# A change to a kernel

A Trainium2 kernel in Tile for eight cores. Each change is traced through the code before it is run; then its result is given, and at the end why.

## The inputs

From the reference program:

~~~python
D_MODEL = 1024
BATCH = 1
SEQ = 512
DEPTH = 1
N_HEADS = 8
HEAD_DIM = 64
ATT_WIDTH = N_HEADS * HEAD_DIM
LRU_WIDTH = 1024
LRU_BLOCKS = 8
LRU_BLOCK_DIM = LRU_WIDTH // LRU_BLOCKS
LRU_C = 8.0
CONV_WIDTH = 4
IN_PROJ = 3 * ATT_WIDTH + 2 * LRU_WIDTH
PL_DIM = 256
N_EXPERTS = 32
TOP_K = 4
D_EXPERT = 1024
SWIGLU_LIMIT = 7.0
SWIGLU_ALPHA = 1.702
Q_BLOCK = 128
MOE_BLOCK = 128
EPS = 1e-6
kernel_name = "hybrid_stickbreak_rglru_moe_block"
~~~

The reference program's inputs, by name, type and shape, before any split over the cores:

~~~text
x: bfloat16 [1, 512, 1024]
p: bfloat16 [1, 1, 512, 256]
norm_mix_g: bfloat16 [1, 1024]
w_in: bfloat16 [1, 1024, 3584]
conv_w: bfloat16 [1, 4, 1024]
conv_b: bfloat16 [1, 1024]
lru_wa: bfloat16 [1, 8, 128, 128]
lru_ba: bfloat16 [1, 1024]
lru_wx: bfloat16 [1, 8, 128, 128]
lru_bx: bfloat16 [1, 1024]
lru_lambda: bfloat16 [1, 1024]
w_att_out: bfloat16 [1, 512, 1024]
w_lru_out: bfloat16 [1, 1024, 1024]
w_merge: bfloat16 [1, 1024, 2048]
b_merge: bfloat16 [1, 2048]
w_out: bfloat16 [1, 1024, 1024]
norm_moe_g: bfloat16 [1, 1024]
w_router: bfloat16 [1, 1024, 32]
b_router: bfloat16 [1, 32]
w_gate_up: bfloat16 [1, 32, 1024, 2048]
b_gate_up: bfloat16 [1, 32, 2048]
w_down: bfloat16 [1, 32, 1024, 1024]
b_down: bfloat16 [1, 32, 1024]
norm_pl_g: bfloat16 [1, 1024]
w_pl_gate: bfloat16 [1, 1024, 1024]
b_pl_gate: bfloat16 [1, 1024]
w_pl_proj: bfloat16 [1, 256, 1024]
norm_pl_post_g: bfloat16 [1, 1024]
norm_final_g: bfloat16 [1024]
~~~

## The kernel

This version passes the check below.

~~~python
import contextlib
import concourse.bass as bass
import concourse.tile as tile
from concourse import mybir
ALL = ("core_a", "core_b", "hbm")
F16 = mybir.dt.float16
F32 = mybir.dt.float32
I32 = mybir.dt.int32
BF = mybir.dt.bfloat16
ACT = mybir.ActivationFunctionType
ALU = mybir.AluOpType
ENG = mybir.EngineType
P = 128
S = 512
D = 1024
CAP = 128
EPS = 1e-6
GROUPS = [list(range(8))]
NW = 11
def input_shard_spec():
    return {
        "conv_w": (None, None, ALL),
        "conv_b": (None, ALL),
        "lru_wa": (None, ALL, None, None),
        "lru_ba": (None, ALL),
        "lru_wx": (None, ALL, None, None),
        "lru_bx": (None, ALL),
        "lru_lambda": (None, ALL),
        "w_out": (None, ALL, None),
        "w_gate_up": (None, ALL, None, None),
        "b_gate_up": (None, ALL, None),
        "w_down": (None, ALL, None, None),
        "b_down": (None, ALL, None),
        "p": (None, None, ALL, None),
    }
def kernel(tc: tile.TileContext, ins: dict, outs: list) -> None:
    nc = tc.nc
    pid = nc.partition_id()
    ins = {k: h[tuple(slice(None) for _ in h.shape)] for k, h in ins.items()}
    outs = [h[tuple(slice(None) for _ in h.shape)] for h in outs]
    v, a, g, t = nc.vector, nc.scalar, nc.gpsimd, nc.tensor
    def all_gather(out_ap, in_ap, pattern, sizes=None):
        with tc.collective(replica_groups=GROUPS, shared_outs=[out_ap], sems=1) as cc:
            (recv,) = cc.sems
            inc = cc.remote_dma_broadcast_einops(out_ap, in_ap, remote_sem=recv, repeat=pattern, sizes=sizes)
            cc.wait_inc(recv, inc, acquire=[out_ap])
    def token_reduce_scatter(out, src, produce, parts):
        w = 4 // parts
        for i in range(parts):
            produce(range(w * i, w * i + w))
            o, x = out[16 * w * i:16 * w * (i + 1), :], src[:, w * i:w * i + w, :]
            with tc.collective(replica_groups=GROUPS, shared_outs=[o], shared_ins=[x], sems=1) as cc:
                inc = cc.remote_dma_broadcast_einops(o, x, remote_sem=cc.sems[0], reduce="R (S p) n f -> S (n p) f", op=ALU.add, sizes={"n": w})
                cc.wait_inc(cc.sems[0], inc, acquire=[o], acquire_for_writing=[x])
    with contextlib.ExitStack() as stack:
        const = stack.enter_context(tc.sbuf_pool(name="const", bufs=1))
        wexp = stack.enter_context(tc.sbuf_pool(name="wexp", bufs=1))
        ps = stack.enter_context(tc.psum_pool(name="ps", bufs=1))
        late = stack.enter_context(tc.sbuf_pool(name="late", bufs=1))
        pre_cm = tc.sbuf_pool(name="pre", bufs=1)
        pre = pre_cm.__enter__()
        def bank(dt=F32):
            return ps.tile([P, 2048 // mybir.dt.size(dt)], dt, tag="bank", bufs=8, name="bank")
        def warm(rhs, lhsT, n):
            o = bank()
            for _ in range(n):
                t.matmul(o[0:lhsT.shape[1], :], lhsT, rhs, start=True, stop=True)
        def after(*prior):
            st = contextlib.ExitStack()
            for p in prior:
                st.enter_context(tc.issue_after(p.ins))
            return st
        def act_tables(name, *prior):
            with after(*prior):
                return a.preload_act_table_set(name)
        chunks = [0]
        def chunk(shape=(P, 8, 512), dt=BF, name="w"):
            if name == "w":
                chunks[0] += 1
            if name.startswith("x") or NW < chunks[0] <= NW + 3:
                w = wexp.tile(list(shape), dt, tag="w3", bufs=3, name=name)
                return w
            return wexp.tile(list(shape), dt, tag="w", bufs=NW, name=name)
        xt = chunk((P, 4, D), BF, "xt")
        xr = ins["x"][0].rearrange("(n p) f -> p n f", p=P)
        for n in range(4):
            nc.sync.dma_start(out=xt[:, n, :], in_=xr[:, n, :])
        xs = chunk((P, 4, D), F16, "xs")
        xT = chunk((P, 8, S), F16, "xT")
        vr1 = pre.tile([18, P], BF, name="vr1")
        vr2 = pre.tile([112, P], BF, name="vr2")
        nc.sync.dma_start(out=vr1[0:8, :], in_=ins["norm_mix_g"][0].rearrange("(r c) -> r c", c=P))
        nc.scalar.dma_start(out=vr1[8:12, :], in_=ins["conv_w"][0])
        nc.scalar.dma_start(out=vr1[12:13, :], in_=ins["conv_b"])
        nc.scalar.dma_start(out=vr1[13:14, :], in_=ins["lru_ba"])
        bm = ins["b_merge"].rearrange("o (t r c) -> (o t) r c", t=2, c=P)
        nc.gpsimd.dma_start(out=vr1[14:15, :], in_=ins["lru_bx"])
        nc.gpsimd.dma_start(out=vr1[15:16, :], in_=ins["lru_lambda"])
        nc.gpsimd.dma_start(out=vr1[16:18, :], in_=bm[:, bass.ds(pid, 1), :].rearrange("t r c -> t (r c)"))
        ident = const.tile([P, P], F16, name="ident")
        identb = const.tile([P, P], BF, name="identb")
        ones = const.tile([P, P], F16, name="ones")
        negones = const.tile([P, P], F16, name="negones")
        negtri = const.tile([P, P], F16, name="negtri")
        trist = const.tile([P, P], F16, name="trist")
        iota1 = const.tile([P, CAP], F16, name="iota1")
        iota_f = const.tile([P, CAP], F32, name="iota_f")
        kc = const.tile([P, 4], F32, name="kc")
        g.memset(ones[:], 1.0)
        g.memset(kc[:, 0:1], -0.5)
        g.memset(kc[:, 1:2], 1e-18)
        g.affine_select(out=ident[:], in_=ones[:], compare_op=ALU.is_equal, fill=0.0, base=0, pattern=[[-1, P]], channel_multiplier=1)
        v.tensor_copy(identb[:], ident[:])
        mhalf = kc[:, 0:1]
        zt = const.tile([P, 512], F16, name="zt")
        v.memset(zt[:], 0.0)
        warm(zt[:], zt[:, 0:P], 15)
        win = ins["w_in"][0].rearrange("(k p) c -> p k c", p=P)
        wmg = ins["w_merge"][0].rearrange("(k p) c -> p k c", p=P)
        Wu = pre.tile([P, 8, P], BF, name="Wu")
        Wqk = pre.tile([P, 8, P], BF, name="Wqk")
        Wv = pre.tile([P, 8, 64], BF, name="Wv")
        Wg = pre.tile([P, 8, P], BF, name="Wg")
        Wma = pre.tile([P, 8, P], BF, name="Wma")
        Wml = pre.tile([P, 8, P], BF, name="Wml")
        Wa = pre.tile([P, P], BF, name="Wa")
        Wx = pre.tile([P, P], BF, name="Wx")
        Wao = pre.tile([P, 4, P], BF, name="Wao")
        Wlo = pre.tile([P, 8, P], BF, name="Wlo")
        Wo = pre.tile([P, D], BF, name="Wo")
        nc.sync.dma_start(out=Wu[:], in_=win[:, :, bass.ds(pid * 128 + 1536, 128)])
        nc.sync.dma_start(out=Wqk[:, :, 0:64], in_=win[:, :, bass.ds(pid * 64, 64)])
        nc.sync.dma_start(out=Wqk[:, :, 64:128], in_=win[:, :, bass.ds(pid * 64 + 512, 64)])
        nc.sync.dma_start(out=Wa[:], in_=ins["lru_wa"][0, 0])
        nc.sync.dma_start(out=Wx[:], in_=ins["lru_wx"][0, 0])
        nc.sync.dma_start(out=Wg[:], in_=win[:, :, bass.ds(pid * 128 + 2560, 128)])
        nc.sync.dma_start(out=Wv[:], in_=win[:, :, bass.ds(pid * 64 + 1024, 64)])
        nc.sync.dma_start(out=Wma[:], in_=wmg[:, :, bass.ds(pid * 128, 128)])
        nc.sync.dma_start(out=Wml[:], in_=wmg[:, :, bass.ds(pid * 128 + 1024, 128)])
        V = late.tile([P, 130], F32, name="V")
        vps = bank(BF)
        t.transpose(vps[:, 0:18], vr1[:], identb[0:18, 0:18])
        v.tensor_copy(V[:, 0:18], vps[:, 0:18])
        HB = late.tile([P, 4], F32, name="HB")
        v.tensor_scalar(HB[:, 0:2], V[:, 13:15], 0.5, None, ALU.mult)
        v.tensor_scalar(HB[:, 2:4], V[:, 16:18], 0.5, None, ALU.mult)
        ssq = pre.tile([P, 4], F32, name="ssq")
        rst = pre.tile([P, 4], F32, name="rst")
        tps = [bank(F16) for _ in range(4)]
        for n in range(4):
            if n % 2:
                a.activation(xs[:, n, :], xt[:, n, :], ACT.Square, accum_out=ssq[:, n:n + 1])
            else:
                v.scalar_tensor_tensor(xs[:, n, :], xt[:, n, :], 1.0, xt[:, n, :], ALU.mult, ALU.mult, accum_out=ssq[:, n:n + 1])
            v.tensor_scalar(rst[:, n:n + 1], ssq[:, n:n + 1], 1.0 / D, EPS, ALU.mult, ALU.add)
            lastpow = g.tensor_tensor(rst[:, n:n + 1], rst[:, n:n + 1], mhalf, ALU.pow)
            v.tensor_scalar(xs[:, n, :], xt[:, n, :], rst[:, n:n + 1], None, ALU.mult)
            for k in range(8):
                t.transpose(tps[k // 2][:, (k % 2) * 512 + n * P:(k % 2) * 512 + (n + 1) * P], xs[:, n, k * P:(k + 1) * P], ident[:])
        c2 = late.tile([P, 2], F32, name="c2")
        a.activation(c2[:, 1:2], V[:, 15:16], ACT.Softplus, scale=-1.0)
        v.tensor_scalar(c2[:, 0:1], c2[:, 1:2], 4.0, None, ALU.mult)
        v.tensor_scalar(c2[:, 1:2], c2[:, 1:2], -4.0, None, ALU.mult)
        for k in range(8):
            src = tps[k // 2][:, (k % 2) * 512:(k % 2) * 512 + 512]
            if k % 2:
                a.activation(xT[:, k, :], src, ACT.Copy, scale=V[:, k:k + 1])
            else:
                v.tensor_scalar(xT[:, k, :], src, V[:, k:k + 1], None, ALU.mult)
        wao = ins["w_att_out"][0].rearrange("(R m p) c -> R p m c", R=8, p=16)
        wlo = ins["w_lru_out"][0].rearrange("(R m p) c -> R p m c", R=8, p=16)
        xown = late.tile([64, D], BF, name="xown")
        wr = late.tile([P, 8, 32], BF, name="wr")
        brt = late.tile([64, 32], BF, name="brt")
        bpg = late.tile([1, D], BF, name="bpg")
        pt = late.tile([64, 256], BF, name="pt")
        gfin = late.tile([64, D], BF, name="gfin")
        plg = late.tile([64, D], F16, name="plg")
        fs = late.tile([64, 12], F32, name="fs")
        with tc.issue_after(lastpow.ins):
            for m in range(8):
                nc.gpsimd.dma_start(out=Wlo[:, m, :], in_=wlo[:, :, m, bass.ds(pid * 128, 128)])
            for m in range(4):
                nc.gpsimd.dma_start(out=Wao[:, m, :], in_=wao[:, :, m, bass.ds(pid * 128, 128)])
        g.memset(negones[:], -1.0)
        g.affine_select(out=negtri[:], in_=negones[:], compare_op=ALU.is_ge, fill=0.0, base=0, pattern=[[-1, P]], channel_multiplier=1)
        g.affine_select(out=trist[:], in_=ones[:], compare_op=ALU.is_gt, fill=0.0, base=0, pattern=[[1, P]], channel_multiplier=-1)
        g.iota(iota_f[:], pattern=[[1, CAP]], base=1, channel_multiplier=0, allow_small_or_imprecise_dtypes=True)
        g.tensor_copy(iota1[:], iota_f[:])
        nc.sync.dma_start(out=Wo[:], in_=ins["w_out"][0])
        gt = late.tile([P, 8, CAP], F16, name="gt")
        ut = late.tile([P, 8, CAP], F16, name="ut")
        yTs = [late.tile([P, 8, CAP], F16, name=f"yT{i}") for i in range(2)]
        for w in (gt, ut, *yTs):
            g.memset(w[:], 0.0)
        own = pre.tile([64, 3 * S], F16, name="own")
        gat = late.tile([P, 4, 3 * S], F16, name="gat", tag="gat")
        e2r = late.tile([64, D], F16, name="e2r")
        pay = late.tile([64, 1056], F16, name="pay")
        X = late.tile([P, 4, 3 * S], F16, name="X", tag="gat")
        Wgu = {}
        Wdn = {}
        held = {}
        def load_half(h):
            n, u = h // 2, h % 2
            e, part = n // 6, n % 6
            if u == 0:
                held[n] = chunk()
            w = held[n]
            k = slice(4 * u, 4 * u + 4)
            if 9 <= h < 32:
                dep = own[0:1, 2 * S - 1:3 * S:S] if h < 15 else (e2[0:1, 3, 511:1023:511] if h < 20 else pay[0:1, 1054:1056])
                g.tensor_copy(w[0:1, 0, u * 256:u * 256 + 2] if part < 4 else w[0:1, 4 * u, 0:2], dep)
            if part < 4:
                src = ins["w_gate_up"][0, e].rearrange("(k p) (u c) -> p k u c", p=P, u=2)[:, :, u, part * 256:(part + 1) * 256]
                nc.sync.dma_start(out=w[:, :, u * 256:(u + 1) * 256], in_=src)
                Wgu[e, part] = w
            else:
                hf = part - 4
                src = ins["w_down"][0, e].rearrange("(k p) c -> p k c", p=P)[:, k, hf * 512:(hf + 1) * 512]
                nc.sync.dma_start(out=w[:, k, :], in_=src)
                Wdn[e, hf] = w
        for h in range(6):
            load_half(h)
        nc.sync.dma_start(out=vr2[0:8, :], in_=ins["norm_moe_g"][0].rearrange("(r c) -> r c", c=P))
        nc.sync.dma_start(out=vr2[8:16, :], in_=ins["norm_pl_g"][0].rearrange("(r c) -> r c", c=P))
        nc.sync.dma_start(out=vr2[80:112, :], in_=ins["b_down"][0].rearrange("e (j c) -> (e j) c", c=P))
        nc.sync.dma_start(out=vr2[16:80, :], in_=ins["b_gate_up"][0].rearrange("e (j c) -> (e j) c", c=P))
        nc.sync.dma_start(out=xown[:], in_=ins["x"][0, bass.ds(pid * 64, 64), :])
        nc.sync.dma_start(out=wr[:], in_=ins["w_router"][0].rearrange("(k p) e -> p k e", p=P))
        nc.sync.dma_start(out=brt[:], in_=ins["b_router"].to_broadcast([64, 32]))
        nc.sync.dma_start(out=bpg[:], in_=ins["b_pl_gate"])
        nc.sync.dma_start(out=pt[:], in_=ins["p"][0, 0])
        nc.sync.dma_start(out=gfin[:], in_=ins["norm_final_g"].unsqueeze(0).to_broadcast([64, D]))
        for h in range(6, 9):
            load_half(h)
        def load_rest(lo, hi):
            for h in range(lo, hi):
                load_half(h)
        def proj(W):
            o = bank()
            for k in range(8):
                t.matmul(o[:], W[:, k, :], xT[:, k, :], start=(k == 0), stop=(k == 7))
            return o
        pu = proj(Wu)
        uc = pre.tile([P, S], F32, name="uc", tag="uca2")
        uch = pre.tile([P, S], F16, name="uch")
        v.tensor_scalar(uc[:], pu[:], V[:, 11:12], V[:, 12:13], ALU.mult, ALU.add)
        for j in range(2):
            sft = 3 - j
            v.scalar_tensor_tensor(uc[:, sft:S], pu[:, 0:S - sft], V[:, 8 + j:9 + j], uc[:, sft:S], ALU.mult, ALU.add)
        v.scalar_tensor_tensor(uch[:, 1:S], pu[:, 0:S - 1], V[:, 10:11], uc[:, 1:S], ALU.mult, ALU.add)
        v.tensor_copy(uch[:, 0:1], uc[:, 0:1])
        pqk = proj(Wqk)
        qT = pre.tile([64, S], F16, name="qT")
        kT = pre.tile([64, S], F16, name="kT")
        a.activation(qT[:], pqk[0:64, :], ACT.Copy, scale=0.125)
        a.copy(kT[:], pqk[64:128, :])
        sps = []
        for b in range(4):
            w = S - b * P
            pz = bank()
            t.matmul(pz[:, 0:w], kT[:, b * P:(b + 1) * P], qT[:, b * P:S], start=True, stop=True)
            sp = pre.tile([P, w], F16, name=f"sp{b}")
            last_sp = a.activation(sp[:], pz[:, 0:w], ACT.Softplus)
            v.tensor_tensor(sp[:, 0:P], sp[:, 0:P], trist[:], ALU.mult)
            sps.append(sp)
        prr = bank()
        t.matmul(prr[:], Wa[:], uch[:], start=True, stop=True)
        pii = bank()
        t.matmul(pii[:], Wx[:], uch[:], start=True, stop=True)
        pg = proj(Wg)
        tr = pre.tile([P, S], F32, name="tr")
        ti = pre.tile([P, S], F16, name="ti")
        tT = pre.tile([P, S], F32, name="tT")
        gl = pre.tile([P, S], F16, name="gl")
        at = pre.tile([P, S], F32, name="at")
        a2 = pre.tile([P, S], F32, name="a2", tag="uca2")
        hs = tr
        pre1 = act_tables("gelu_apprx_tanh_and_others", last_sp)
        with after(pre1):
            th = [a.activation(tr[:], prr[:], ACT.Tanh, bias=HB[:, 0:1], scale=0.5),
                  a.activation(tT[:], tr[:], ACT.Tanh, bias=c2[:, 0:1], scale=c2[:, 0:1]),
                  a.activation(ti[:], pii[:], ACT.Tanh, bias=HB[:, 1:2], scale=0.5),
                  a.activation(gl[:], pg[:], ACT.Gelu_apprx_tanh)]
        pre2 = act_tables("natural_log_exp_and_others", *th)
        with after(pre2):
            a.activation(at[:], tr[:], ACT.Exp, bias=c2[:, 1:2], scale=c2[:, 1:2])
        bt = pre.tile([P, S], F16, name="bt")
        rt_ = tT
        v.scalar_tensor_tensor(bt[:], ti[:], 1.0, uch[:], ALU.add, ALU.mult)
        v.tensor_tensor(a2[:], at[:], at[:], ALU.mult)
        v.scalar_tensor_tensor(a2[:], a2[:], 1.0, tT[:], ALU.add, ALU.mult)
        with after(pre2):
            a.activation(rt_[:], a2[:], ACT.Ln, bias=kc[:, 1:2])
            lexp = [a.activation(rt_[:], rt_[:], ACT.Exp, scale=-0.5)]
        v.tensor_tensor(a2[:], a2[:], rt_[:], ALU.mult)
        v.tensor_tensor(hs[:], a2[:], rt_[:], ALU.mult)
        v.tensor_tensor(a2[:], a2[:], bt[:], ALU.mult)
        v.scalar_tensor_tensor(a2[:], hs[:], 3.0, a2[:], ALU.subtract, ALU.mult)
        v.tensor_tensor_scan(hs[:], at[:], a2[:], 0.0, ALU.mult, ALU.add)
        for hf in range(2):
            v.tensor_tensor(own[:, hf * S:(hf + 1) * S], hs[hf * 64:(hf + 1) * 64, :], gl[hf * 64:(hf + 1) * 64, :], ALU.mult)
        pv = bank()
        for n in range(4):
            for k in range(8):
                t.matmul(pv[:, n * 64:(n + 1) * 64], xT[:, k, n * P:(n + 1) * P], Wv[:, k, :], start=(k == 0), stop=(k == 7))
        vv = pre.tile([P, 4, 64], F16, name="vv")
        v.tensor_copy(vv[:].rearrange("p a b -> p (a b)"), pv[:, 0:256])
        pat = bank()
        for b in range(4):
            w = S - b * P
            pw = bank()
            t.matmul(pw[:, 0:w], kT[:, b * P:(b + 1) * P], qT[:, b * P:S], start=True, stop=False)
            for c in range(b, 4):
                t.matmul(pw[:, (c - b) * P:w], (negtri if c == b else negones)[:], sps[c][:], start=False, stop=(c == 3))
            ww = pre.tile([P, S], F16, name="ww", tag="ww", bufs=2)
            with after(pre2):
                lexp.append(a.activation(ww[:, 0:w], pw[:, 0:w], ACT.Exp))
            v.tensor_tensor(ww[:, 0:P], ww[:, 0:P], trist[:], ALU.mult)
            t.matmul(pat[0:64, b * P:S], vv[:, b, :], ww[:, 0:w], start=(b == 0), stop=(b == 3))
        v.tensor_copy(own[:, 2 * S:3 * S], pat[0:64, :])
        pma = proj(Wma)
        pml = proj(Wml)
        ta = pre.tile([P, S], F16, name="ta")
        tl = pre.tile([P, S], F16, name="tl")
        pre3 = act_tables("exp_and_others", *lexp)
        with after(pre3):
            a.activation(ta[:], pma[:], ACT.Tanh, bias=HB[:, 2:3], scale=0.5)
            a.activation(tl[:], pml[:], ACT.Tanh, bias=HB[:, 3:4], scale=0.5)
        all_gather(gat[:], own[:], "R (n p) f -> S (R p) n f", sizes={"n": 4})
        load_rest(9, 15)
        warm(sps[0][:], trist[:], 16)
        v.tensor_scalar(tl[:], tl[:], -0.25, -0.25, ALU.mult, ALU.add)
        py = bank()
        for n in range(4):
            t.matmul(py[:], Wao[:, n, :], gat[:, n, 2 * S:3 * S], start=(n == 0), stop=(n == 3))
        m1 = uch
        m2 = bt
        mg = pre.tile([P, 4, 8, 16], F16, name="mg")
        v.scalar_tensor_tensor(m1[:], ta[:], 1.0, py[:], ALU.add, ALU.mult)
        py2 = bank()
        for hf in range(2):
            for n in range(4):
                t.matmul(py2[:], Wlo[:, hf * 4 + n, :], gat[:, n, hf * S:(hf + 1) * S], start=(hf + n == 0), stop=(hf + n == 4))
        v.tensor_tensor(m2[:], tl[:], py2[:], ALU.mult)
        v.tensor_tensor(mg[:], m1[:].rearrange("p (s n q) -> p n s q", s=8, n=4), m2[:].rearrange("p (s n q) -> p n s q", s=8, n=4), ALU.add)
        e2 = late.tile([P, 4, 3 * S], F16, name="e2", tag="gat")
        def out_proj(tiles):
            for n in tiles:
                for hf in range(2):
                    o = bank()
                    t.matmul(o[:], mg[:, n].rearrange("p s q -> p (s q)"), Wo[:, hf * 512:(hf + 1) * 512], start=True, stop=True)
                    if hf:
                        v.tensor_scalar(e2[:, n, hf * 512:(hf + 1) * 512], o[:], 0.5, None, ALU.mult)
                    else:
                        a.activation(e2[:, n, hf * 512:(hf + 1) * 512], o[:], ACT.Copy, scale=0.5)
        token_reduce_scatter(e2r, e2[:, :, 0:D], out_proj, 1)
        load_rest(15, 20)
        vps2 = bank(BF)
        t.transpose(vps2[:, 0:112], vr2[:], identb[0:112, 0:112])
        v.tensor_copy(V[:, 18:130], vps2[:, 0:112])
        wrg = late.tile([P, 8, 32], F16, name="wrg")
        v.tensor_tensor(wrg[:], wr[:], V[:, 18:26].unsqueeze(2).to_broadcast([P, 8, 32]), ALU.mult)
        h1 = late.tile([64, D], F32, name="h1")
        sc = late.tile([64, 8], F32, name="sc")
        jk = late.tile([64, D], F16, name="jk")
        for hf in range(2):
            c = slice(hf * 512, hf * 512 + 512)
            v.tensor_tensor(h1[:, c], xown[:, c], e2r[:, c], ALU.add)
            a.activation(jk[:, c], h1[:, c], ACT.Square, scale=1.0 / 32, accum_out=sc[:, hf:hf + 1])
        v.tensor_scalar(sc[:, 2:3], sc[:, 0:1], sc[:, 1:2], EPS, ALU.add, ALU.add)
        g.tensor_tensor(sc[:, 3:4], sc[:, 2:3], mhalf[0:64], ALU.pow)
        a.activation(pay[:, 0:512], h1[:, 0:512], ACT.Copy, scale=sc[:, 3:4])
        v.tensor_scalar(pay[:, 512:1024], h1[:, 512:1024], sc[:, 3:4], None, ALU.mult)
        x2T = late.tile([P, 8, 64], F16, name="x2T")
        tpx = bank(F16)
        for k in range(8):
            t.transpose(tpx[:, k * 64:(k + 1) * 64], pay[:, k * P:(k + 1) * P], ident[0:64, 0:64])
        v.tensor_copy(x2T[:].rearrange("p k q -> p (k q)"), tpx[:, 0:512])
        pl = bank()
        for k in range(8):
            t.matmul(pl[0:64, 0:32], x2T[:, k, :], wrg[:, k, :], start=(k == 0), stop=(k == 7))
        lg = late.tile([64, 32], F32, name="lg")
        m8 = late.tile([64, 8], F32, name="m8")
        ex = late.tile([64, 32], F32, name="ex")
        v.tensor_tensor(lg[:], pl[0:64, 0:32], brt[:], ALU.add)
        v.max(m8[:], lg[:])
        v.tensor_scalar(sc[:, 4:5], m8[:, 0:1], -1.0, None, ALU.mult)
        exps = a.activation(ex[:], lg[:], ACT.Exp, bias=sc[:, 4:5], scale=1.0)
        act_tables("sigmoid_and_others", exps)
        v.tensor_scalar(lg[:], lg[:], m8[:, 3:4], None, ALU.is_ge)
        v.scalar_tensor_tensor(ex[:], ex[:], 1.0, lg[:], ALU.mult, ALU.mult, accum_out=sc[:, 5:6])
        v.reciprocal(sc[:, 5:6], sc[:, 5:6])
        v.tensor_scalar(pay[:, 1024:1056], ex[:], sc[:, 5:6], None, ALU.mult)
        pre_cm.__exit__(None, None, None)
        mo = stack.enter_context(tc.sbuf_pool(name="moe", bufs=1))
        all_gather(X[:, :, 0:1056], pay[:], "R (n p) f -> S (R p) n f", sizes={"n": 4})
        load_rest(20, 48)
        warm(x2T[:].rearrange("p k q -> p (k q)"), trist[:], 13)
        Wpp = chunk()
        gpost = Wpp[0:64, 4:6, :].rearrange("p h c -> p (h c)")
        nc.sync.dma_start(out=Wpp[:, 0:4, :].rearrange("p (k h) c -> p k (h c)", h=2), in_=ins["w_pl_proj"][0].rearrange("(k p) c -> p k c", p=P))
        nc.sync.dma_start(out=gpost, in_=ins["norm_pl_post_g"].to_broadcast([64, D]))
        Wpg = []
        for hf in range(2):
            w = chunk()
            nc.sync.dma_start(out=w[:], in_=ins["w_pl_gate"][0].rearrange("(k p) c -> p k c", p=P)[:, :, hf * 512:(hf + 1) * 512])
            Wpg.append(w)
        G = mo.tile([P, 4, 4], F32, name="G")
        M = mo.tile([P, 4, 4], F16, name="M")
        v.tensor_copy(G[:], X[:, :, 1024:1056][:, :, bass.ds(pid * 4, 4)])
        v.tensor_scalar(M[:], G[:], 0.0, None, ALU.is_gt)
        pc = bank()
        for n in range(4):
            t.matmul(pc[:, 0:4], ones[:], M[:, n, :], start=(n == 0), stop=(n == 3))
        pp = bank()
        t.matmul(pp[:, 0:16], trist[:], M[:].rearrange("p n e -> p (n e)"), start=True, stop=False, skip_group_check=True)
        for n in range(3):
            for n2 in range(n + 1, 4):
                t.matmul(pp[:, n2 * 4:n2 * 4 + 4], ones[:], M[:, n, :], start=False, stop=(n == 2), skip_group_check=True)
        cnt = mo.tile([P, 4], I32, name="cnt")
        v.tensor_scalar(cnt[:], pc[:, 0:4], 16.0, float(CAP), ALU.max, ALU.min)
        pos1 = mo.tile([P, 4, 4], F32, name="pos1")
        v.scalar_tensor_tensor(pos1[:].rearrange("p n e -> p (n e)"), pp[:, 0:16], 1.0, M[:].rearrange("p n e -> p (n e)"), ALU.add, ALU.mult)
        Sel = mo.tile([P, 4, 4, CAP], BF, name="Sel")
        posh = mo.tile([P, 4, 4], F16, name="posh")
        v.tensor_copy(posh[:], pos1[:])
        SGT = mo.tile([P, 4, 4, P], F16, name="SGT")
        for e in range(4):
            v.tensor_tensor(Sel[:, :, e, :], iota1[:].unsqueeze(1).to_broadcast([P, 4, CAP]), posh[:, :, e:e + 1].to_broadcast([P, 4, CAP]), ALU.is_equal)
        rt, rv, ra = [], [], []
        def widths(e):
            val = nc.values_load(cnt[0:1, e:e + 1], engines=[ENG.PE, ENG.Activation, ENG.DVE], min_val=16, max_val=CAP,
                                 skip_runtime_bounds_check_because="clamped to [16, CAP] by the instruction that wrote it")
            for eng, lst in ((t, rt), (v, rv), (a, ra)):
                r = eng.shape_register(e)
                eng.move_shape([r], [[(1, val)]])
                lst.append(r)
        def gather(e):
            widths(e)
            xe = mo.tile([P, 8, CAP], BF, name="xe", tag="xe", bufs=4)
            for k4 in range(2):
                o = bank()
                for kk in range(4):
                    k = k4 * 4 + kk
                    for n in range(4):
                        t.matmul(o[:, kk * CAP:(kk + 1) * CAP].shape_from_register(rt[e]), X[:, n, k * P:(k + 1) * P],
                                 Sel[:, n, e, :].shape_from_register(rt[e]), start=(n == 0), stop=(n == 3))
                for kk in range(4):
                    k = k4 * 4 + kk
                    src = o[:, kk * CAP:(kk + 1) * CAP]
                    if kk % 2:
                        a.activation(xe[:, k, :].shape_from_register(ra[e]), src.shape_from_register(ra[e]), ACT.Copy, scale=V[:, 18 + k:19 + k])
                    else:
                        v.tensor_scalar(xe[:, k, :].shape_from_register(rv[e]), src.shape_from_register(rv[e]), V[:, 18 + k:19 + k], None, ALU.mult)
            return xe
        def scatter_weights(e):
            SG = mo.tile([P, 4, CAP], F16, name="SG", tag="SG", bufs=2)
            for n in range(4):
                v.tensor_scalar(SG[:, n, :], iota1[:], pos1[:, n, e:e + 1], G[:, n, e:e + 1], ALU.is_equal, ALU.mult)
            o = bank(F16)
            for n in range(4):
                t.transpose(o[:, n * P:(n + 1) * P], SG[:, n, :], ident[:])
            a.copy(SGT[:, e].rearrange("p n q -> p (n q)"), o[:, 0:512])
        def gate_up(e, xe):
            actT = mo.tile([P, 8, CAP], BF, name="actT", tag="actT", bufs=2)
            sg = mo.tile([P, 8, CAP], F16, name="sg", tag="sg", bufs=2)
            for j2 in range(4):
                W = Wgu[e, j2]
                o = bank()
                for q in range(4):
                    for k in range(8):
                        t.matmul(o[:, q * CAP:(q + 1) * CAP].shape_from_register(rt[e]), W[:, k, q * P:(q + 1) * P],
                                 xe[:, k, :].shape_from_register(rt[e]), start=(k == 0), stop=(k == 7))
                for q in range(2):
                    j = j2 * 2 + q
                    c = 34 + e * 16 + j
                    v.tensor_scalar(gt[:, j, :].shape_from_register(rv[e]), o[:, q * CAP:(q + 1) * CAP].shape_from_register(rv[e]),
                                    V[:, c:c + 1], 7.0, ALU.add, ALU.min)
                    a.activation(ut[:, j, :].shape_from_register(ra[e]), o[:, (q + 2) * CAP:(q + 3) * CAP].shape_from_register(ra[e]),
                                 ACT.Identity, bias=V[:, c + 8:c + 9])
                sl = slice(j2 * 2, j2 * 2 + 2)
                a.activation(sg[:, sl], gt[:, sl], ACT.Sigmoid, scale=1.702)
                v.tensor_scalar(ut[:, sl], ut[:, sl], 7.0, -7.0, ALU.min, ALU.max)
                v.tensor_tensor(sg[:, sl], sg[:, sl], gt[:, sl], ALU.mult)
                v.scalar_tensor_tensor(actT[:, sl], ut[:, sl], 1.0, sg[:, sl], ALU.add, ALU.mult)
            return actT
        ys = {}
        def down(e, actT):
            yT = yTs[e % 2]
            y = mo.tile([P, D], F16, name="y", tag="y", bufs=4)
            for hf in range(2):
                o = bank()
                for q in range(4):
                    for k in range(8):
                        t.matmul(o[:, q * CAP:(q + 1) * CAP].shape_from_register(rt[e]), Wdn[e, hf][:, k, q * P:(q + 1) * P],
                                 actT[:, k, :].shape_from_register(rt[e]), start=(k == 0), stop=(k == 7))
                for q in range(4):
                    d = hf * 4 + q
                    c = 98 + e * 8 + d
                    src = o[:, q * CAP:(q + 1) * CAP]
                    if q % 2:
                        a.activation(yT[:, d, :].shape_from_register(ra[e]), src.shape_from_register(ra[e]), ACT.Identity, bias=V[:, c:c + 1])
                    else:
                        v.tensor_scalar(yT[:, d, :].shape_from_register(rv[e]), src.shape_from_register(rv[e]), V[:, c:c + 1], None, ALU.add)
            o = bank(F16)
            for d in range(8):
                t.transpose(o[:, d * P:(d + 1) * P], yT[:, d, :], ident[:])
            for hf in range(2):
                (v.tensor_copy if hf else a.copy)(y[:, hf * 512:(hf + 1) * 512], o[:, hf * 512:(hf + 1) * 512])
            ys[e] = y
        e4r = e2r
        e4 = mo.tile([P, 4, D], F16, name="e4")
        xes = [gather(0), gather(1)]
        acts = [gate_up(0, xes[0])]
        scatter_weights(0)
        xes.append(gather(2))
        acts.append(gate_up(1, xes[1]))
        down(0, acts[0])
        scatter_weights(1)
        xes.append(gather(3))
        acts.append(gate_up(2, xes[2]))
        down(1, acts[1])
        scatter_weights(2)
        scatter_weights(3)
        down(2, acts[2])
        acts.append(gate_up(3, xes[3]))
        for n in range(4):
            for hf in range(2):
                o = bank()
                for i in range(3):
                    t.matmul(o[:], SGT[:, i, n, :], ys[i][:, hf * 512:(hf + 1) * 512], start=(i == 0), stop=(i == 2))
                (v.tensor_copy if hf else a.copy)(e4[:, n, hf * 512:(hf + 1) * 512], o[:])
        down(3, acts[3])
        def combine(tiles):
            for n in tiles:
                for hf in range(2):
                    o = bank()
                    dst = e4[:, n, hf * 512:(hf + 1) * 512]
                    if not hf:
                        t.matmul(o[:], ident[:], dst, start=True, stop=False)
                    t.matmul(o[:], SGT[:, 3, n, :], ys[3][:, hf * 512:(hf + 1) * 512], start=(hf == 1), stop=True)
                    if hf:
                        v.tensor_tensor(dst, o[:], dst, ALU.add)
                    else:
                        a.copy(dst, o[:])
        gs = mo.tile([64, D], F16, name="gs")
        token_reduce_scatter(e4r, e4[:, :, 0:D], combine, 2)
        ptT = mo.tile([P, 2, 64], BF, name="ptT")
        tb = bank(BF)
        for k in range(2):
            t.transpose(tb[:, k * 64:(k + 1) * 64], pt[:, k * P:(k + 1) * P], identb[0:64, 0:64])
        v.tensor_copy(ptT[:].rearrange("p k q -> p (k q)"), tb[:, 0:128])
        plv = X[0:64, 0, 0:D]
        for hf in range(2):
            o = bank()
            c = slice(hf * 512, hf * 512 + 512)
            for k in range(2):
                t.matmul(o[0:64, :], ptT[:, k, :], Wpp[:, 2 * k + hf, :], start=(k == 0), stop=(k == 1))
            v.tensor_copy(plv[:, c], o[0:64, :])
            a.activation(gs[:, c], o[0:64, :], ACT.Square, scale=1.0 / 32, accum_out=fs[:, hf:hf + 1])
        def rstd(i):
            v.tensor_scalar(fs[:, i + 2:i + 3], fs[:, i:i + 1], fs[:, i + 1:i + 2], EPS, ALU.add, ALU.add)
            g.tensor_tensor(fs[:, i + 3:i + 4], fs[:, i + 2:i + 3], mhalf[0:64], ALU.pow)
            return fs[:, i + 3:i + 4]
        r = rstd(0)
        v.scalar_tensor_tensor(plg[:], plv, r, gpost, ALU.mult, ALU.mult)
        warm(x2T[:].rearrange("p k q -> p (k q)"), trist[:], 40)
        hn = pay
        hg = mo.tile([64, D], F32, name="hg")
        jf = jk
        ob = pay[:, 0:1024].bitcast(BF)
        hnT = mo.tile([P, 8, 64], F16, name="hnT")
        for hf in range(2):
            c = slice(hf * 512, hf * 512 + 512)
            v.tensor_tensor(h1[:, c], h1[:, c], e4r[:, c], ALU.add)
            a.activation(jf[:, c], h1[:, c], ACT.Square, scale=1.0 / 32, accum_out=fs[:, 4 + hf:5 + hf])
        r = rstd(4)
        a.activation(hn[:, 0:512], h1[:, 0:512], ACT.Copy, scale=r)
        v.tensor_scalar(hn[:, 512:1024], h1[:, 512:1024], r, None, ALU.mult)
        tb2 = bank(F16)
        for k in range(8):
            t.transpose(tb2[:, k * 64:(k + 1) * 64], hn[:, k * P:(k + 1) * P], ident[0:64, 0:64])
        v.tensor_tensor(hnT[:], tb2[:, 0:512].rearrange("p (k q) -> p k q", k=8), V[:, 26:34].unsqueeze(2).to_broadcast([P, 8, 64]), ALU.mult)
        for hf in range(2):
            c = slice(hf * 512, hf * 512 + 512)
            o = bank()
            t.matmul(o[0:64, :], ones[0:1, 0:64], bpg[0:1, c], start=True, stop=False)
            for k in range(8):
                t.matmul(o[0:64, :], hnT[:, k, :], Wpg[hf][:, k, :], start=False, stop=(k == 7))
            a.activation(gs[:, c], o[0:64, :], ACT.Sigmoid)
            v.tensor_tensor(gs[:, c], gs[:, c], plg[:, c], ALU.mult)
            v.tensor_tensor(h1[:, c], h1[:, c], gs[:, c], ALU.add)
            a.activation(jf[:, c], h1[:, c], ACT.Square, scale=1.0 / 32, accum_out=fs[:, 8 + hf:9 + hf])
        for hf in range(2):
            c = slice(hf * 512, hf * 512 + 512)
            v.tensor_tensor(hg[:, c], h1[:, c], gfin[:, c], ALU.mult)
        r = rstd(8)
        a.activation(ob[:, 0:512], hg[:, 0:512], ACT.Copy, scale=r)
        v.tensor_scalar(ob[:, 512:1024], hg[:, 512:1024], r, None, ALU.mult)
        oall = chunk((P, 4, D), BF, "oall")
        all_gather(oall[:], ob, "R (n p) f -> S (R p) n f", sizes={"n": 4})
        osrc = outs[0][0].rearrange("(R n p) f -> R p n f", R=8, n=4)
        for n in range(4):
            (nc.scalar if n % 2 else nc.sync).dma_start(out=osrc[:, :, n, :], in_=oall[:, n, :])
~~~

## The check

Each version is built for the chip and then run in the instruction-level simulator with its race detector on. The run must end, and the outputs must be finite and agree with the reference within bounds. A version can fail by a data race, a semaphore race, a deadlock, NaN or inf, wrong values, a read of memory that it has not written, or a refusal by the build. The simulator fills memory that was never written with NaN and refuses most reads of bytes that still belong to an earlier tile. Tile gives a tile its slot at its first write; tiles of one tag take their slots in the order in which the code first writes them, while other ready work may be reordered; a deadlock over slots is found when the kernel is built. The race detector takes semaphore waits and drains, with what follows from them, as order. Queue order serves between TensorE's matmuls and transposes, except in the row-tile case below; on another engine it does not order a compute instruction's write after an earlier compute instruction's read, whatever the distance. It also counts as data races, when nothing orders them, two engines on one PSUM bank and 32-partition quadrant, reads included; two matmuls from different row tiles of one tiling mode into one bank and quadrant; and two Pool instructions in which different Q7 cores both read or both write the same 16 partitions, the cores being counted from each operand's start partition. A wait on an engine's compute instruction covers its earlier compute instructions. Most reads of SBUF or PSUM bytes last written under another tensor's name are refused, padding included.

## Change 1, to the kernel above

~~~diff
--- before.py
+++ after.py
@@ -187,6 +187,7 @@
         g.affine_select(out=trist[:], in_=ones[:], compare_op=ALU.is_gt, fill=0.0, base=0, pattern=[[1, P]], channel_multiplier=-1)
         g.iota(iota_f[:], pattern=[[1, CAP]], base=1, channel_multiplier=0, allow_small_or_imprecise_dtypes=True)
         g.tensor_copy(iota1[:], iota_f[:])
+        g.memset(iota1[:, 48:], 9999.0)
         nc.sync.dma_start(out=Wo[:], in_=ins["w_out"][0])
         gt = late.tile([P, 8, CAP], F16, name="gt")
         ut = late.tile([P, 8, CAP], F16, name="ut")
@@ -420,7 +421,11 @@
             for n2 in range(n + 1, 4):
                 t.matmul(pp[:, n2 * 4:n2 * 4 + 4], ones[:], M[:, n, :], start=False, stop=(n == 2), skip_group_check=True)
         cnt = mo.tile([P, 4], I32, name="cnt")
-        v.tensor_scalar(cnt[:], pc[:, 0:4], 16.0, float(CAP), ALU.max, ALU.min)
+        v.tensor_scalar(cnt[:], pc[:, 0:4], 16.0, 48.0, ALU.max, ALU.min)
+        cmax = mo.tile([P, 1], F32, name="cmax")
+        v.tensor_reduce(cmax[:], pc[:, 0:4], mybir.AxisListType.X, ALU.max)
+        cmi = mo.tile([P, 1], I32, name="cmi")
+        v.tensor_copy(cmi[:], cmax[:])
         pos1 = mo.tile([P, 4, 4], F32, name="pos1")
         v.scalar_tensor_tensor(pos1[:].rearrange("p n e -> p (n e)"), pp[:, 0:16], 1.0, M[:].rearrange("p n e -> p (n e)"), ALU.add, ALU.mult)
         Sel = mo.tile([P, 4, 4, CAP], BF, name="Sel")
@@ -533,6 +538,53 @@
                     t.matmul(o[:], SGT[:, i, n, :], ys[i][:, hf * 512:(hf + 1) * 512], start=(i == 0), stop=(i == 2))
                 (v.tensor_copy if hf else a.copy)(e4[:, n, hf * 512:(hf + 1) * 512], o[:])
         down(3, acts[3])
+        def overflow():
+            Gp = mo.tile([P, 4, 4], F32, name="Gp")
+            v.tensor_scalar(Gp[:], pos1[:], 48.0, None, ALU.is_gt)
+            v.tensor_tensor(Gp[:], Gp[:], G[:], ALU.mult)
+            xf = chunk((P, 8, S), BF, "w_xf")
+            for k in range(8):
+                o = bank(F16)
+                for n in range(4):
+                    t.transpose(o[:, n * P:(n + 1) * P], X[:, n, k * P:(k + 1) * P], ident[:])
+                v.tensor_scalar(xf[:, k, :], o[:, 0:S], V[:, 18 + k:19 + k], None, ALU.mult)
+            af = chunk((P, 8, S), BF, "w_af")
+            sf = chunk((P, 4, S), F16, "w_sf")
+            for e in range(4):
+                for part in range(4):
+                    W = chunk((P, 8, 512), BF, "w_f")
+                    for u in range(2):
+                        src = ins["w_gate_up"][0, e].rearrange("(k p) (u c) -> p k u c", p=P, u=2)[:, :, u, part * 256:(part + 1) * 256]
+                        nc.sync.dma_start(out=W[:, :, u * 256:(u + 1) * 256], in_=src)
+                    for q in range(2):
+                        j = part * 2 + q
+                        c = 34 + e * 16 + j
+                        og, ou = bank(), bank()
+                        for k in range(8):
+                            t.matmul(og[:], W[:, k, q * P:(q + 1) * P], xf[:, k, :], start=(k == 0), stop=(k == 7))
+                        for k in range(8):
+                            t.matmul(ou[:], W[:, k, (q + 2) * P:(q + 3) * P], xf[:, k, :], start=(k == 0), stop=(k == 7))
+                        v.tensor_scalar(sf[:, 0, :], og[:], V[:, c:c + 1], 7.0, ALU.add, ALU.min)
+                        a.activation(sf[:, 2, :], sf[:, 0, :], ACT.Sigmoid, scale=1.702)
+                        v.tensor_scalar(sf[:, 1, :], ou[:], V[:, c + 8:c + 9], 7.0, ALU.add, ALU.min)
+                        v.tensor_scalar(sf[:, 1, :], sf[:, 1, :], -7.0, None, ALU.max)
+                        v.tensor_tensor(sf[:, 2, :], sf[:, 2, :], sf[:, 0, :], ALU.mult)
+                        v.scalar_tensor_tensor(af[:, j, :], sf[:, 1, :], 1.0, sf[:, 2, :], ALU.add, ALU.mult)
+                brow = chunk((1, D), BF, "w_b")
+                nc.sync.dma_start(out=brow[:], in_=ins["b_down"][0, e:e + 1, :])
+                for hf in range(2):
+                    W = chunk((P, 8, 512), BF, "w_f")
+                    nc.sync.dma_start(out=W[:], in_=ins["w_down"][0, e].rearrange("(k p) c -> p k c", p=P)[:, :, hf * 512:(hf + 1) * 512])
+                    for n in range(4):
+                        o = bank()
+                        t.matmul(o[:], ones[0:1, 0:P], brow[0:1, hf * 512:(hf + 1) * 512], start=True, stop=False)
+                        for k in range(8):
+                            t.matmul(o[:], af[:, k, n * P:(n + 1) * P], W[:, k, :], start=False, stop=(k == 7))
+                        dst = e4[:, n, hf * 512:(hf + 1) * 512]
+                        v.scalar_tensor_tensor(dst, o[:], Gp[:, n, e:e + 1], dst, ALU.mult, ALU.add)
+        over = nc.values_load(cmi[0:1, 0:1], min_val=0, max_val=S, skip_runtime_bounds_check_because="a count of at most S tokens")
+        with tc.If(over > 48):
+            overflow()
         def combine(tiles):
             for n in tiles:
                 for hf in range(2):
~~~

### Trace

1. Hunks in order.
- `g.memset(iota1[:, 48:], 9999.0)`: Pool write to the last 80 of 128 F16 columns of `iota1`.
- `cnt` clamp: upper bound 128 becomes 48. New `cmax` (F32 [128,1]) and `cmi` (I32 [128,1]) in pool `mo`, read from the PSUM bank `pc`.
- `overflow()`: new `Gp` in `mo`; 31 tiles from `chunk(...)`; banks from tag "bank"; DMAs on SP; in-place adds into `e4`.
- `values_load` of `cmi`, then `tc.If(over > 48)` around `overflow()`.

2. The memset. It follows `g.tensor_copy(iota1[:], iota_f[:])` on Pool. Both operands start at partition 0, so each core writes its own 16 partitions twice. The overlap is within one tile, and Tile tracks that WAW. In F16, 9999 rounds to 10000, which is finite. `posh` never exceeds 512, so slots 48..127 of `Sel` match no token. `SG` compares `iota1` with `pos1`, with the same result. The readers are all DVE and come later. Columns 0..47 hold 1..48.

3. Does the smaller clamp leave unwritten columns to be read? `val` is at most 48 and at least 16, so `xe` columns from `val` upward are unwritten, as with small counts before. Reads of `xe` use `shape_from_register(rt[e])`, the same width. `gt`, `ut` and `yTs` were memset to 0 over all columns, so the full-width Sigmoid, the `actT` writes and the transposes of `yT` see written data. A later expert may leave an older expert's columns in `yT`; they are finite, and the `SG` column above that expert's count is zero. A row above 48 contributes 0. Closed by `g.memset(w[:], 0.0)`.

4. `cmax`/`cmi`. `v.tensor_reduce(cmax[:], pc[:, 0:4], mybir.AxisListType.X, ALU.max)` reduces along the free dimension, one PSUM input, SBUF output, F32: legal for DVE. The positional argument order is not defined by the printed lines. `pc` holds sums over all partitions, via `ones`, so every partition has the same counts. `cmi` converts an integer-valued float of at most 512: exact. The reader is partition 0 of `cmi`, written by the copy. `cnt` and `cmax` are both on DVE, so no second engine touches `pc`'s bank at that moment.

5. Is the branch taken? 512 tokens × 4 choices over 32 experts average 64 per expert, and `cmi` is the maximum of four. It is very likely above 48 on most or all cores. There is no collective inside, so cores that disagree do not wait on one another there.

6. Slots. `chunks[0]` at this point is 24 weight tiles + `Wpp` + two `Wpg` = 27. The new names "w_xf", "w_af", "w_sf", "w_f", "w_b" neither equal "w" nor start with "x", and 11 < 27 <= 14 is false, so all go to tag "w" with 11 slots. Before the branch, tag "w" has chunks 1..11 and 15..27, the last three of which stay live past the branch. Inside, `xf`, `af` and `sf` stay live, 6 in total. That leaves 5 for the rotation of 4 + 1 + 2 tiles per expert, 28 in all.
First trip: `xf` needs a slot of an expert-2 or expert-3 weight. The last readers are `gate_up(3, ...)` and `down(3, acts[3])`, written before the branch. Middle trip, e=1: `w_f` part 0 takes a free slot or one whose matmuls are done inside the branch. Last trip, e=3: the second `w_down` tile likewise. No allocated tile waits on something after the branch.

7. Would a fixed rotation change that? The eleventh allocation after `Wpp` would land on `Wpp`, whose reader comes after the branch, which would be a deadlock. The slot allocator takes from a free pool, so a live `Wpp` is skipped. `oall`, after the branch, then finds many freed slots. No cycle.

8. Space, since the total may be close.
- `wexp`: 14 × 8192 = 114688. The new chunks are at most 8192 (`sf` 4096, `brow` 2048), so no tag grows.
- `const`: 7 × 256 + 512 + 32 + 1024 = 3360.
- `late`: about 42592, with `gat` counted once at 12288.
- `moe`: `Sel` + `SGT` 8192, `xe` 8192, `SG` 2048, `actT` + `sg` 8192, `y` 8192, `e4` 8192, `gs` 2048, `ptT` 256, `hg` 4096, `hnT` 1024, small ones 224, new ones 128: 50784.
- Sum 211424. The Trainium skill's SBUF page gives about 208 KiB usable. It fits by about 1,400 bytes. Rounding every small tile to 128 bytes would add 1440. `pre` was exited before `mo` opened and is smaller.

9. `overflow()` values. `Gp` is `pos1 > 48` times `G`: exactly the tokens that `Sel` and `SG` dropped, with no double count at 48, since `iota1[47]` is 48. `xf[:, k, :]` takes four F16 transposes of `X`, 512 of the bank's 1024 F16 elements, scaled by `V[:, 18 + k]`, the gain `gather` uses. The weight layout with `u` halves at 0 and 256 equals `load_half`: gate at `q`, up at `q + 2`. Biases `c` and `c + 8` match. The gate is min 7; up is clamped to ±7; `(up + 1) * gate * sigmoid` matches `gate_up`.

10. Down part. `brow` is K=1, F16 `ones` against BF, the same mix as the `bpg` matmul. `ins["b_down"][0, e:e + 1, :]` is [1,1024] of the core's four rows. Tokens lie on the output partitions, so `Gp[:, n, e:e + 1]` is a correct per-partition scalar. The `e4` add has one PSUM input and one SBUF input, legal for DVE. `e4` held experts 0..2 from the loop above, fully written; `combine` then adds expert 3. Tokens with `Gp` zero add 0 × finite.

11. Ordering inside. `sf[:, 0, :]` is rewritten by DVE after ACT read it, `af` by DVE after PE read it, each under one tile name, so Tile places the waits. `og` and `ou` are separate banks, read by DVE only. Each group runs `start=(k == 0)` to `stop=(k == 7)` alone in its bank. The bias group too is alone in its bank, so its `start` clears no other group's bits, the hazard the Trainium skill's PSUM page warns of.

12. After the branch. `token_reduce_scatter` reads `e4` after `combine`. `X` is overwritten through `plv` only later, and the transposes inside the branch read it earlier; Tile tracks that WAR. `Gp`, `xf`, `af`, `sf` are not read outside, so an untaken branch leaves no unwritten read. ACT uses only Sigmoid inside, in the set already loaded.

13. Weighing. No certain fault was found. The riskiest new access is the rotation of tag "w" inside the branch with `Wpp` and both `Wpg` tiles held; it closes on `bufs=NW` leaving five free slots and on allocation from a free pool. Residual risks are that slot behaviour inside a conditional block, the thin space margin, and the argument order of `tensor_reduce`. The forecast is a pass.

Verdict before the run: it passes the check (chance of passing: 71 in 100).

### Result

The version deadlocked.

~~~text
concourse.bass_interp.DeadlockException: Deadlock detected!
Tile w_xf_2096 (needed by I-2092, BassTileConditionalBlock from kernel.py::586) is waiting for a slot of tag 'w' of pool 'wexp' (bufs=11); only 3 of that tag's slots are held (by w_724, w_727, w_729), but this control-flow block can't start until as many are free as its body uses.
If the tiles on a line above must be live at the same time, raise bufs= for their tag or give some of them another tag.
Core 0, ins I-3341, InstMatmult from kernel.py::594 deadlocked waiting for instruction I-3259, InstTensorScalarPtr from kernel.py::584 to complete in instruction I-3341
Core 0, ins I-3341, InstMatmult from kernel.py::594 deadlocked waiting for instruction I-3329, InstMatmult from kernel.py::580 to start in instruction I-3341
Core 0, ins I-3342, InstMatmult from kernel.py::595 deadlocked waiting for instruction I-3341, InstMatmult from kernel.py::594 to start in instruction I-3342
Core 0, ins I-3342, InstMatmult from kernel.py::595 deadlocked waiting for instruction I-3329, InstMatmult from kernel.py::580 to start in instruction I-3342
Core 0, ins I-3343, InstTensorCopy from kernel.py::599 deadlocked waiting for instruction I-3341, InstMatmult from kernel.py::594 to complete in instruction I-3343
Core 0, ins I-3343, InstTensorCopy from kernel.py::599 deadlocked waiting for instruction I-3342, InstMatmult from kernel.py::595 to complete in instruction I-3343
Core 0, ins I-3343, InstTensorCopy from kernel.py::599 deadlocked waiting for instruction I-3259, InstTensorScalarPtr from kernel.py::584 to complete in instruction I-3343
Core 0, ins I-3343, InstTensorCopy from kernel.py::599 deadlocked waiting for instruction I-3329, InstMatmult from kernel.py::580 to start in instruction I-3343
Core 0, ins I-3345, InstMatmult from kernel.py::595 deadlocked waiting for instruction I-3341, InstMatmult from kernel.py::594 to start in instruction I-3345
[cut]
~~~

## Trying a fix

`w_xf_2096`, needed by conditional block `I-2092`, waits for tag `w`: 3 of its 11 slots are held, and the block starts only when as many are free as its body uses. The holders `w_724`, `w_727` and `w_729` are likely `Wpp` and both `Wpg` tiles, read only after the branch, so 8 can be free. The body creates `xf`, `af`, `sf` and 4 + 1 + 2 tiles for each of four experts, 31 in all, likely spreading over more than 8 slots. The `chunk` calls in the loops for `W` and `brow` set this off; rotation inside cannot start. The message is cut after `I-3345`. A repair needs a body demand of at most 8. Reusing three `W` tiles and one `brow` makes 7 tiles, without more SBUF and without moving the later tiles.

~~~diff
--- before.py
+++ after.py
@@ -551,7 +551,9 @@
             af = chunk((P, 8, S), BF, "w_af")
             sf = chunk((P, 4, S), F16, "w_sf")
+            wf = [chunk((P, 8, 512), BF, "w_f") for _ in range(3)]
+            brow = chunk((1, D), BF, "w_b")
             for e in range(4):
                 for part in range(4):
-                    W = chunk((P, 8, 512), BF, "w_f")
+                    W = wf[part % 3]
                     for u in range(2):
                         src = ins["w_gate_up"][0, e].rearrange("(k p) (u c) -> p k u c", p=P, u=2)[:, :, u, part * 256:(part + 1) * 256]
@@ -571,8 +573,7 @@
                         v.tensor_tensor(sf[:, 2, :], sf[:, 2, :], sf[:, 0, :], ALU.mult)
                         v.scalar_tensor_tensor(af[:, j, :], sf[:, 1, :], 1.0, sf[:, 2, :], ALU.add, ALU.mult)
-                brow = chunk((1, D), BF, "w_b")
                 nc.sync.dma_start(out=brow[:], in_=ins["b_down"][0, e:e + 1, :])
                 for hf in range(2):
-                    W = chunk((P, 8, 512), BF, "w_f")
+                    W = wf[hf + 1]
                     nc.sync.dma_start(out=W[:], in_=ins["w_down"][0, e].rearrange("(k p) c -> p k c", p=P)[:, :, hf * 512:(hf + 1) * 512])
                     for n in range(4):
~~~

Seven tiles of tag `w` need at most seven slots under any counting, and eight can be free, so the block can start. Each reload of `wf` or `brow` is a write after PE reads of the same tile, which Tile orders. No tag grows, so the space total stands. The body may want all eight banks, but no bank is live across the branch. What remains is a second fault that the deadlock hid in the branch or at its join. Chance of passing: 77 in 100.

The patched version passed the check.

The run confirms that a body of seven tag `w` tiles can start beside the three held ones, and the deadlock is gone; the patched version was not run on a chip. The patch cures the fault and keeps the overflow path, giving up only fresh weight and bias tiles inside the branch. "A repair needs a body demand of at most 8" is too strict: moving `Wpp` and `Wpg` to tag `w3` would free slots instead, though that was not run.

## Why change 1 failed

The deciding rule comes from the message: a conditional block can't start until as many slots of a tag are free as its body uses, so its demand must fit beside every tile that is held until after it. Live tiles inside the body, five at the least (`xf`, `af`, `sf`, `brow` and one `w_f`), do not bound that demand. Before the change no tile was made inside an `If`, so each tile waited for one slot of its own.

On a chip. The build stops while the instructions are being ordered, so no program exists and nothing reaches a chip.

The trace in hindsight. Steps 6 and 7 went wrong. Step 6 counted correctly: 27 chunks, three live past the branch, 28 rotating tiles. It then assumed that it is enough for body tiles to claim slots one by one ("That leaves 5 for the rotation"), and step 7 concluded "No cycle" because a free pool skips a live `Wpp`. Step 6's closing sentence, "No allocated tile waits on something after the branch", is what the message refutes. Neither step asked what the `If` as a whole must have before it starts.

Step 13 repeated the error by closing its riskiest access on "five free slots", though it did list slot behaviour in a conditional block as a residual risk. The space sum of step 8 is not contradicted: the patched version keeps the same pools. No second fault showed in the run of the patched version.

To carry over. When a change puts tile allocations inside a `tc.If`, compare the slots that the whole body uses on each tag with those free at entry, after subtracting tiles whose readers come after the block; if the rotation would spread over the tag, allocate its tiles once in the body and reuse them, or free slots by giving the held tiles or the body's tiles another tag.
